# A change to a kernel

A Trainium2 kernel in raw Bass for eight cores. Each change is traced through the code before it is run; then its result is given, and at the end why.

## The inputs

From the reference program:

~~~python
D_MODEL = 1024
BATCH = 8
SEQ = 4096
DEPTH = 1
D_FF = 2816
D_A = D_MODEL
D_B = D_MODEL
GROUP = 128
CONV_A = 31
CONV_B = 3
EPS = 1e-6
SPLITS = (D_A, 2 * D_A, 2 * D_A + D_B, 2 * D_A + 2 * D_B, 2 * D_A + 3 * D_B, 2 * D_A + 3 * D_B + D_MODEL)
D_IN = 2 * D_A + 3 * D_B + 2 * D_MODEL
kernel_name = "macaron_gated_conformer_shortconv_hybrid"
def setup_inputs(seed: int = 0) -> dict:
    key = jax.random.key(seed)
    ks = jax.random.split(key, 24)
    f32 = jnp.float32
    def nrm(k, shape, fan_in):
        return jax.random.normal(k, shape, f32) * (fan_in ** -0.5)
    def gain(k, shape):
        return 1.0 + 0.01 * jax.random.normal(k, shape, f32)
    L = DEPTH
    return {
        "x": jax.random.normal(ks[0], (BATCH, SEQ, D_MODEL), f32),
        "ffn1_norm": gain(ks[1], (L, D_MODEL)),
        "ffn1_w_gate": nrm(ks[2], (L, D_MODEL, D_FF), D_MODEL),
        "ffn1_w_up": nrm(ks[3], (L, D_MODEL, D_FF), D_MODEL),
        "ffn1_w_down": nrm(ks[4], (L, D_FF, D_MODEL), D_FF),
        "mix_norm": gain(ks[5], (L, D_MODEL)),
        "w_in": nrm(ks[6], (L, D_MODEL, D_IN), D_MODEL),
        "a_dw_w": nrm(ks[7], (L, CONV_A, D_A), CONV_A),
        "a_dw_b": 0.01 * jax.random.normal(ks[8], (L, D_A), f32),
        "a_ln_g": gain(ks[9], (L, D_A)),
        "a_ln_b": 0.01 * jax.random.normal(ks[10], (L, D_A), f32),
        "a_w_out": nrm(ks[11], (L, D_A, D_MODEL), D_A),
        "b_conv_w": nrm(ks[12], (L, CONV_B, D_B), CONV_B),
        "b_w_out": nrm(ks[13], (L, D_B, D_MODEL), D_B),
        "w_o": nrm(ks[14], (L, D_MODEL, D_MODEL), D_MODEL),
        "ffn2_norm": gain(ks[15], (L, D_MODEL)),
        "ffn2_w_gate": nrm(ks[16], (L, D_MODEL, D_FF), D_MODEL),
        "ffn2_w_up": nrm(ks[17], (L, D_MODEL, D_FF), D_MODEL),
        "ffn2_w_down": nrm(ks[18], (L, D_FF, D_MODEL), D_FF),
        "final_norm": gain(ks[19], (D_MODEL,)),
    }
~~~

## The kernel

This version passes the check below. Parts that the changes do not touch are left out, as marked.

~~~python
import numpy as np
import concourse.bass as bass
import concourse.mybir as mybir
from contextlib import ExitStack
from concourse.bass_utils import run_bass_kernel_spmd
F32 = mybir.dt.float32
BF16 = mybir.dt.bfloat16
ALU = mybir.AluOpType
AF = mybir.ActivationFunctionType
N_CORES = 8
D = 1024
KC = 8
SEQ = 4096
W = 1024
NB = W // 512
NT = SEQ // W
FF = 2816
FC = FF // 128
DN = 11
CA = 31
CB = 3
HA = CA - 1
HB = CB - 1
EPS = 1e-6
V_FFN1, V_MIX, V_FFN2, V_FINAL = 0, 8, 16, 24
V_ADWB, V_ALNG, V_ALNB, V_ADW = 32, 40, 48, 56
V_BCW = V_ADW + 8 * CA
NV = V_BCW + 8 * CB
RING = 6 // NB
NSLOT = 6
NFP = 5
NSTG = 8
NSQ = 2
NABUF = 2
NCX = 1
NST = 8
NWB = 6
PHASES = [[(1, 1), (2, 1)], [(3, 1, 0), (0, 2)], [(3, 1, 1), (1, 2)], [(2, 2, 0), (2, 2, 1)], [(3, 2, 0), (3, 2, 1)]]
UNITS = [(0, 1)] + [u for ph in PHASES for u in ph]
LAST = UNITS[-1]
RESIDENT = [u for u in UNITS if u[:2] in ((0, 1), (NT - 1, 2))]
HALVED = [u[0] for n, ph in enumerate(PHASES) for u in ph[:1] if u[:2] == (n - 1, 2)]
def span(a):
    if isinstance(a, tuple) and len(a) == 3:
        return a[2] * 512, a[2] * 512 + 512
    return 0, W
def tile(a):
    return a[0] if isinstance(a, tuple) else a
def merged_key(t, e):
    return (t, 0, e) if t in HALVED else t
def parts(t, which):
    return [u for u in UNITS if u[:2] == (t, which)]
KINDS = [("gu1", FC), ("dn1", DN), ("hd", 8), ("tl", 12), ("gg", 8), ("yy", 8), ("oo", 4), ("gu2", FC), ("dn2", DN)]
PID = {}
for _k, _n in KINDS:
    for _i in range(_n):
        PID[_k, _i] = len(PID)
NSLAB = len(PID)
SLABW = 16 * 128
def write_at(pid_key):
    kind, i = pid_key
    if kind in ("gu1", "dn1"):
        return i % 2
    if kind == "gu2":
        return 1 if i % 3 == 2 else 0
    if kind == "dn2":
        return i % 2
    return 1
def _blocks(w, c):
    kc = w.shape[0] // 128
    return w[:, c * 128:(c + 1) * 128].reshape(kc, 128, 128)
def pack_weights(inp):
    win = inp["w_in"][0]
    seqs = {}
    for n in "12":
        wg, wu, wd = (inp["ffn%s_w_%s" % (n, p)][0] for p in ("gate", "up", "down"))
        seqs["gu" + n] = [blk for f in range(FC) for w in (wg, wu) for blk in _blocks(w, f)]
        seqs["dn" + n] = [blk for d in range(KC) for blk in _blocks(wd, d)]
    seqs["hd"] = [blk for j in range(8) for c in (j, 8 + j) for blk in _blocks(win, c)]
    seqs["tl"] = [blk for j in range(8) for c in (32 + j, 24 + j, 16 + j) for blk in _blocks(win, c)]
    seqs["gg"] = [blk for i in range(8) for c in (40 + i, 48 + i) for blk in _blocks(win, c)]
    seqs["yy"] = [blk for i in range(8) for w in (inp["a_w_out"][0], inp["b_w_out"][0]) for blk in _blocks(w, i)]
    seqs["oo"] = [blk for i in range(8) for blk in _blocks(inp["w_o"][0], i)]
    out = np.empty((NSLAB, 128, SLABW), np.float32)
    for (kind, i), n in PID.items():
        out[n] = np.concatenate(seqs[kind][16 * i:16 * i + 16], axis=1)
    return out
def pack_vecs(inp):
    v = np.zeros((128, NV), np.float32)
    def col(a):
        return np.asarray(a, np.float32).reshape(8, 128).T
    v[:, V_FFN1:V_FFN1 + 8] = col(inp["ffn1_norm"][0])
    v[:, V_MIX:V_MIX + 8] = col(inp["mix_norm"][0])
    v[:, V_FFN2:V_FFN2 + 8] = col(inp["ffn2_norm"][0])
    v[:, V_FINAL:V_FINAL + 8] = col(inp["final_norm"])
    v[:, V_ADWB:V_ADWB + 8] = col(inp["a_dw_b"][0])
    v[:, V_ALNG:V_ALNG + 8] = col(inp["a_ln_g"][0])
    v[:, V_ALNB:V_ALNB + 8] = col(inp["a_ln_b"][0])
    adw = np.asarray(inp["a_dw_w"][0], np.float32)
    v[:, V_ADW:V_ADW + 8 * CA] = adw.reshape(CA, 8, 128).transpose(2, 1, 0).reshape(128, 8 * CA)
    bcw = np.asarray(inp["b_conv_w"][0], np.float32)
    v[:, V_BCW:V_BCW + 8 * CB] = bcw.reshape(CB, 8, 128).transpose(2, 1, 0).reshape(128, 8 * CB)
    return v
MM = 216.0 * NB
SLACK = 400.0
COST_PE = {"f": 16 * MM, "d": 22 * MM, "head": 16 * MM, "tail": 24 * MM, "g": 16 * MM, "m": 16 * MM, "o": 8 * MM,
           "xs": MM, "ds": MM, "os": MM, "lp": 8 * MM}
_TT = (W + 145) / 0.96
_ST = (W + 207) / 0.96
COST_DVE = {"f": _TT, "d": _TT, "u": _ST, "um": _ST, "fin": _ST, "head": _TT, "tail": 2 * _TT + 2 * _ST + (W / 2 + 150) / 0.96,
            "l1": 3 * _TT, "l2": W * 6.4 + _TT, "ln": 2 * _TT, "m": 3 * _TT, "o": _TT, "rx": W * 6.4, "rd": W * 6.4, "ro": W * 6.4}
def plan():
    order = []
    pe = [0.0]
    dve = [0.0]
    taps = []
    heads = []
    late = []
    ready = {"um": -1, "ln": -1}
    def cost(table, kind, a):
        c = table.get(kind, 0.0)
        return c / 2 + (80.0 if table is COST_DVE else 0.0) if c and span(a) != (0, W) else c
    def put(kind, a, b=0):
        order.append((kind, a, b))
        pe[0] += cost(COST_PE, kind, a)
        if kind in COST_DVE:
            at = pe[0] if kind in COST_PE else 0.0
            dve[0] = max(dve[0], at) + cost(COST_DVE, kind, a)
    def tap():
        t, j, k = taps.pop(0)
        order.append(("tap", t, (j, k)))
        dve[0] += _ST
    def fill(until):
        dve[0] = max(dve[0], pe[0])
        while taps and dve[0] + _ST <= until + SLACK:
            tap()
    def head():
        if heads and len(taps) <= 12:
            t, j = heads[0]
            if ready["um"] >= t and (t == 0 or ready["ln"] >= 8 * (t - 1) + j):
                heads.pop(0)
                fill(pe[0] + COST_PE["head"])
                put("head", t, j)
                taps.extend((t, j, k) for k in range(1, CA))
    def flush():
        while late and late[0][0] <= 0:
            put(*late.pop(0)[1])
    def main(kind, a, b):
        fill(pe[0] + cost(COST_PE, kind, a))
        put(kind, a, b)
        for x in late:
            x[0] -= 1
        flush()
        head()
        pe[0] = max(pe[0], dve[0] - (RING - 1) * 8 * MM)
    def unit(u, nxt, same, um_for, fin_for, merged):
        first_xs = 3 if merged is None else 11
        every = 2 if merged is None else 1
        other = nxt is not None and nxt[:2] == u[:2] and same
        for f in range(FC):
            main("f", u, f)
            if merged is not None and f < 7:
                main("o", merged, f + 1)
                late.append([2, ("os", merged, f + 1)])
                if f == 6:
                    late.append([2, ("ro", merged, 0)])
            if fin_for is not None and 1 <= f < 9:
                put("fin", fin_for, f - 1)
            if u == (1, 1) and 2 <= f < 6:
                put("um", 0, 2 * f - 4)
                put("um", 0, 2 * f - 3)
                if f == 5:
                    ready["um"] = 0
            if other and 6 <= f < 14:
                put("u", nxt, f - 6)
            if nxt is not None and nxt[1] == 1 and nxt[2:] != (1,):
                if first_xs <= f < first_xs + 8 * every and (f - first_xs) % every == 0:
                    put("xs", nxt[0], (f - first_xs) // every)
                if f == 20:
                    put("rx", nxt[0])
        for d in range(KC):
            main("d", u, d)
            late.append([1, ("ds", u, d)])
            if d == KC - 1:
                late.append([1, ("rd", u, 0)])
            if same and not other:
                put("u", nxt, d)
            elif um_for is not None and d > 0:
                put("um", um_for, d - 1)
        if u == LAST:
            for x in late:
                x[0] = 0
            flush()
            for k in range(KC):
                put("fin", u, k)
    def mixer(t, nxt, um_for, fin_for):
        fill(pe[0] + COST_PE["tail"])
        put("tail", t, 0)
        if um_for is not None:
            put("um", um_for, KC - 1)
            ready["um"] = um_for
        for x in late:
            x[0] = 0
        flush()
        norm = {"la": 0, "lp": False, "l2": False, "ln": 0}
        def norm_step(forced):
            if norm["l2"]:
                for _ in range(3):
                    if norm["ln"] < KC:
                        put("ln", t, norm["ln"])
                        ready["ln"] = 8 * t + norm["ln"]
                        norm["ln"] += 1
            elif norm["lp"]:
                put("l2", t)
                norm["l2"] = True
            elif norm["la"] == KC:
                put("lp", t, 0)
                put("lp", t, 1)
                put("l1", t)
                norm["lp"] = True
            else:
                while forced and taps:
                    tap()
                whole = taps[0][1] if taps else KC
                for _ in range(4):
                    if norm["la"] < whole:
                        put("la", t, norm["la"])
                        norm["la"] += 1
        norm_step(False)
        for j in range(1, KC):
            main("tail", t, j)
            norm_step(j >= 3)
        main("g", t, 0)
        norm_step(True)
        for i in range(1, KC):
            main("g", t, i)
            norm_step(True)
            if fin_for is not None:
# ... lines 239 to 272 left out
    fin_for = merged = None
    for p, ph in enumerate(PHASES):
        if p == 0:
            heads.extend((0, j) for j in range(KC))
# ... lines 277 to 283 left out
        if p < NT:
# ... lines 285 to 288 left out
            if p + 1 < NT:
                heads.extend((p + 1, j) for j in range(KC))
            mixer(p, PHASES[p + 1][0], p + 1 if p + 1 < NT else None, fin_for)
            fin_for = None
            merged = None if p in HALVED else p
    return order
ORDER = plan()
U_BUF = {(0, 1): 1}
for _p, _ph in enumerate(PHASES):
    for _u in _ph:
        U_BUF[_u] = (_p + 1) % 2
# ... lines 300 to 308 left out
        self.freed = []
        self.fp = {}
        self.fp_freed = []
        self.sq = {}
        self.stg = {}
        self.stg_list = []
        self.stg_prev = []
        entry, counts, owner = 0, [0] * NSTG, [None] * NSTG
        self.store = {}
        self.stat_freed = []
        self.stat = {}
        self.root = {}
        for s in ORDER:
            kind, a, b = s
            n = num[s]
            frees = {"f": [("silu", n), ("act", n)], "d": [("h", n)], "head": [("th", n), ("glu", n)],
                     "tail": [("bx", n), ("cx", n), ("bact", n)], "g": [("tha", n), ("thb", n)],
                     "m": [("t1", n), ("t2", n)], "o": [("h2", n)]}.get(kind)
            if kind == "lp" and b == 0:
                frees = [("var", n // 2 + 1)]
            if frees:
                self.group[s] = len(self.freed)
                self.freed += [(sem[k], v) for k, v in frees]
            fps = {"f": [("act", n)], "head": [("glu", n)], "tail": [("cx", n), ("bact", n)],
                   "g": [("mm", n), ("mm", n)]}.get(kind)
            if fps:
                self.fp[s] = len(self.fp_freed)
                self.fp_freed += [(sem[k], v) for k, v in fps]
            if kind in ("xs", "ds", "os"):
                self.sq[s] = len(self.sq)
            if kind in ("rx", "rd", "ro"):
                self.root[s] = len(self.root) + 1
            if kind in ("xs", "ds", "os") and b == 0 or kind == "lp" and b == 0:
                self.stat[s] = len(self.stat_freed)
                if kind == "lp":
                    self.stat_freed.append((sem["mean"], n // 2 + 1))
                else:
                    self.stat_freed.append((sem["root"], len(self.root) + 1))
            staged = kind in ("xs", "um", "fin") or kind in ("u", "d") and a not in RESIDENT or kind == "o"
            if kind in ("xs", "um") and a == 0 or kind == "fin" and a in RESIDENT:
                staged = False
            if staged:
                wide = (span(a)[1] - span(a)[0]) // 512
                if entry % NSTG + wide > NSTG:
                    entry += 1
                e = entry % NSTG
                entry += wide
                counts[e] += 16
                self.stg[s] = (e, wide, counts[e])
                self.stg_list.append(s)
                self.stg_prev.append([o for n, o in enumerate(owner[e:e + wide]) if o is not None and (n == 0 or o != owner[e])])
                for n in range(wide):
                    owner[e + n] = s
            if kind == "d" and a[:2] != (NT - 1, 2) or kind == "fin" and a != LAST or kind == "o" and tile(a) != NT - 1:
                self.store[s] = len(self.store)
        self.slabs = []
        self.slab = {}
        self.released = []
        at = {}
        self.pos = {}
        for i, s in enumerate(ORDER):
            self.pos[s] = i
        for s in ORDER:
            kind, a, b = s
            if kind in ("f", "d"):
                keys = [("gu%d" % a[1], b)] if kind == "f" else [("dn%d" % a[1], c) for c in range(22 * b // 16, (22 * b + 21) // 16 + 1)]
                own = (kind, a)
            elif kind == "head":
                keys, own = [("hd", b)], (kind, a)
            elif kind == "tail":
                keys, own = [("tl", c) for c in range(24 * b // 16, (24 * b + 23) // 16 + 1)], (kind, a)
            elif kind in ("g", "m"):
                keys, own = [("gg" if kind == "g" else "yy", b)], (kind, a)
            elif kind == "o":
                keys, own = [("oo", b // 2)], (kind, a)
            else:
                continue
            end = {"f": "up", "d": "down", "head": "av", "tail": "bb", "g": "gb", "m": "yb", "o": "out"}[kind]
            for key in keys:
                if (own, key) not in at:
                    at[own, key] = len(self.slabs)
                    self.slabs.append(key)
                    self.released.append(None)
                n = at[own, key]
                self.slab[s, key] = n
                self.released[n] = (sem[end], num[s], s)
        used, self.casts, self.backs, self.landing, self.wb = {}, [], [], [], {}
        cnt = {}
        self.wb_of = {}
        for n, key in enumerate(self.slabs):
            c = used.get(key, 0)
            used[key] = c + 1
            cast = c <= write_at(key)
            self.casts.append(cast)
            slot = (n % NSLOT, cast)
            cnt[slot] = cnt.get(slot, 0) + 16
            self.landing.append(cnt[slot])
            if c == write_at(key) and key in self.slabs[n + 1:]:
                self.wb[n] = len(self.wb)
                self.wb_of[key] = self.wb[n]
        self.load_at = {}
        for n in range(len(self.slabs)):
            i = 0 if n < NSLOT else self.pos[self.released[n - NSLOT][2]]
            self.load_at.setdefault(i, []).append(n)
        self.back_at = {}
        first = {}
        for key, n in self.slab.items():
            first.setdefault(n, self.pos[key[0]])
        for n in self.wb:
            self.back_at.setdefault(first[n], []).append(n)
        self.stage_at = {}
        at = 0
        for m, s in enumerate(self.stg_list):
            i = max([self.pos[o] + 1 for o in self.stg_prev[m]] + [self.pos[o] + 12 for o in self.sources(s)] + [0])
            at = max(at, min(i, self.pos[s]))
            self.stage_at.setdefault(at, []).append(m)
    def sources(self, s):
        kind, a, b = s
        if kind == "um" or kind == "o":
            return [("d", u, b) for u in parts(tile(a), 1)]
        if kind in ("u", "d") and a[1] == 2:
            return [("o", merged_key(a[0], e), b) for e in (a[2:] if a[0] in HALVED else (0,))]
        if kind == "fin":
            return [("d", a, b)]
        return []
SEMS = ["gate", "up", "silu", "act", "down", "h", "av", "ag", "th", "hin", "hout", "tap0", "glu", "tap", "bxp", "bcp", "bb",
        "bx", "cin", "cout", "cx", "v", "bact", "ga", "gb", "tha", "thb", "ya", "yb", "t1", "t2", "mm", "out", "h2",
        "sq", "stat", "root", "rstd", "u", "um", "fin", "la", "lp", "mean", "msq", "var", "lvar", "lroot", "lrs", "nmr", "lmul", "ladd", "aact",
        "ones", "zero", "hist", "vec", "half"]
def build():
    nc = bass.Bass("TRN2", target_bir_lowering=False)
    xT = nc.dram_tensor("xT", [NT, KC, 128, W], F32, kind="ExternalInput").ap()
    wpack = nc.dram_tensor("wpack", [NSLAB, 128, SLABW], F32, kind="ExternalInput").ap()
    vecs_d = nc.dram_tensor("vecs", [128, NV], F32, kind="ExternalInput").ap()
    outT = nc.dram_tensor("outT", [NT, KC, 128, W], F32, kind="ExternalOutput").ap()
    wbf = nc.dram_tensor("wbf", [NSLAB, 128, SLABW], BF16).ap()
    hs = nc.dram_tensor("hs", [NT, KC, 128, W], F32).ap()
    with ExitStack() as st:
        def sb(name, shape, dt):
            return st.enter_context(nc.sbuf_tensor(name, shape, dt))
        ub = [sb("ub%d" % i, [128, KC, W], BF16) for i in range(2)]
        reg = sb("reg", [128, 24, W], BF16)
        acc = sb("acc", [128, KC, W], F32)
        abuf = [sb("abuf%d" % i, [128, HA + W], F32) for i in range(NABUF)]
        cxb = [sb("cx%d" % i, [128, HB + W], F32) for i in range(NCX)]
        ahist = sb("ahist", [128, KC, HA], F32)
        bhist = sb("bhist", [128, KC, HB], F32)
        stage = sb("stg", [128, NSTG * 512], F32)
        sq = [sb("sq%d" % i, [128, W], BF16) for i in range(NSQ)]
        fp = [sb("fp%d" % i, [128, W], F32) for i in range(NFP)]
        rsX = sb("rsX", [128, W], F32)
        rsM = [sb("rsM%d" % i, [128, W], F32) for i in range(2)]
        rs2 = sb("rs2", [128, W], F32)
        vecs = sb("vecs_sb", [128, NV], F32)
        ones = sb("ones", [128, 128], BF16)
        slots = [sb("wslot%d" % i, [128, SLABW], BF16) for i in range(NSLOT)]
        ring = [st.enter_context(nc.psum_tensor("ps%d" % i, [128, W], F32)) for i in range(RING)]
        statp = [st.enter_context(nc.psum_tensor("pst%d" % i, [128, W], F32)) for i in range(2 // NB)]
        S = {k: st.enter_context(nc.semaphore("s_" + k)) for k in SEMS}
        s_load = [st.enter_context(nc.semaphore("s_load%d" % i)) for i in range(NSLOT)]
        s_cast = [st.enter_context(nc.semaphore("s_cast%d" % i)) for i in range(NSLOT)]
        s_stage = [st.enter_context(nc.semaphore("s_stage%d" % i)) for i in range(NSTG)]
        s_store = [st.enter_context(nc.semaphore("s_store%d" % i)) for i in range(NST)]
        s_out = st.enter_context(nc.semaphore("s_final"))
        s_back = [st.enter_context(nc.semaphore("s_back%d" % i)) for i in range(NWB)]
        s_x0 = [st.enter_context(nc.semaphore("s_x%d" % i)) for i in range(KC)]
        T = Tables(S)
        num = T.num
        H = W // 2
        act = [reg[:, f, :] for f in range(FC)]
        bact = [reg[:, j, :] for j in range(8)]
        aact = [reg[:, 8 + j, :] for j in range(8)]
        mm = [reg[:, 16 + j, :] for j in range(8)]
        nmr = reg[:, 16:18, :].rearrange("p a b -> p (a b)").bitcast(F32)
        lnr = reg[:, 18:20, :].rearrange("p a b -> p (a b)").bitcast(F32)
        def landed(n):
            return (s_cast if T.casts[n] else s_load)[n % NSLOT], T.landing[n]
        def stored(s):
            n = T.store[s]
            return s_store[n % NST], 16 * (n // NST + 1)
        def written(key):
            n = T.wb_of[key]
            return s_back[n % NWB], 16 * (n // NWB + 1)
        def staged(s):
            e, _, count = T.stg[s]
            return s_stage[e], count
        def chunk(s):
            e, wide, _ = T.stg[s]
            return stage[:, e * 512:(e + wide) * 512]
        def wblk(n, c):
            return slots[n % NSLOT][:, (c % 16) * 128:(c % 16 + 1) * 128]
        def col(c):
            return vecs[:, c:c + 1]
        def rs_of(s):
            kind, a, _ = s
            lo, hi = span(a)
            if kind == "rx":
                return rsX[:]
            if kind == "ro":
                return rs2[:, lo:hi]
            return (rsM[a[0] % 2] if a[1] == 1 else rs2)[:, lo:hi]
        def rs_for(s):
            kind, a, _ = s
            lo, hi = span(a)
            if kind == "um":
                return rsM[a % 2][:]
            if kind == "fin":
                return rs2[:, lo:hi]
            return (rsX if a[1] == 1 else rs2)[:, lo:hi]
        def root_for(s):
            kind, a, _ = s
            if kind == "um":
                return ("rd", parts(a, 1)[-1], 0)
            if kind == "fin":
                return ("rd", a, 0)
            return ("rx", a[0], 0) if a[1] == 1 else ("ro", merged_key(*(a + (0,))[::2]), 0)
        def scaled(s):
            kind, a, _ = s
            if kind == "rx":
                return S["u"], num["u", parts(a, 1)[-1], 7]
            if kind == "ro":
                return S["u"], num["u", parts(tile(a), 2)[-1] if tile(a) == a else (a[0], 2, a[2]), 7]
            return (S["um"], num["um", a[0], 7]) if a[1] == 1 else (S["fin"], num["fin", a, 7])
        def roots_before(s):
            found = []
            for half in range(*span(s[1]), 512):
                prev = [o for o in ORDER[:T.pos[s]] if o[0] in ("rx", "rd", "ro") and span(o[1])[0] <= half < span(o[1])[1]
                        and rs_of(o).tensor.name == rs_of(s).tensor.name]
                if prev and prev[-1] not in found:
                    found.append(prev[-1])
            return found
        def ps(g):
            return ring[g % RING]
        def strips(t):
            return [t[:, e * 512:(e + 1) * 512] for e in range(NB)]
        def tensor_program(pe):
            def block(out, lhs, rhs, first, last, a=None):
                lo, hi = span(a)
                for e in range(lo, hi, 512):
                    r = pe.matmul(out[:, e:e + 512], lhsT=lhs, rhs=rhs[:, e:e + 512], start=first, stop=last)
                return r
            def eight(out, n, base, rhs, a=None):
                for k in range(KC):
                    r = block(out, wblk(n, base + k), rhs[k], k == 0, k == KC - 1, a)
                return r
            def warm(n):
                for _ in range(n):
                    pe.matmul(ring[RING - 1][:, 0:512], lhsT=ones[:], rhs=act[0][:, 0:512], start=True, stop=True)
            pe.wait_ge(S["ones"], 1)
            pe.wait_ge(S["zero"], 1)
            warm(8)
            for s in ORDER:
                kind, a, b = s
                if kind == "f":
                    n = T.slab[s, ("gu%d" % a[1], b)]
                    u = [ub[U_BUF[a]][:, k, :] for k in range(KC)]
                    g = T.group[s]
                    pe.wait_ge(*landed(n))
                    if g >= RING:
                        pe.wait_ge(*T.freed[g - RING])
                    if b == 0:
                        for k in range(KC):
                            pe.wait_ge(S["u"], num["u", a, k])
                            r = block(ps(g), wblk(n, k), u[k], k == 0, k == KC - 1, a)
                    else:
                        r = eight(ps(g), n, 0, u, a)
                    r.then_inc(S["gate"], 1)
                    if g + 1 >= RING:
                        pe.wait_ge(*T.freed[g + 1 - RING])
                    eight(ps(g + 1), n, 8, u, a).then_inc(S["up"], 1)
                elif kind == "d":
                    g = T.group[s]
                    pe.wait_ge(*T.freed[g - RING])
                    for f in range(FC):
                        c = 22 * b + f
                        n = T.slab[s, ("dn%d" % a[1], c // 16)]
                        if f == 0 or c % 16 == 0:
                            pe.wait_ge(*landed(n))
                        if b == 0 and (f == 0 or f > 18):
                            pe.wait_ge(S["act"], num["f", a, max(f, 18)])
                        r = block(ps(g), wblk(n, c), act[f], f == 0, f == FC - 1, a)
                    r.then_inc(S["down"], 1)
                elif kind in ("xs", "ds", "os"):
                    if s in T.stat and T.stat[s]:
                        pe.wait_ge(*T.stat_freed[T.stat[s] - 1])
                    pe.wait_ge(S["sq"], T.sq[s] + 1)
                    block(statp[0], ones[:], sq[T.sq[s] % NSQ][:], b == 0, b == KC - 1, a).then_inc(S["stat"], 1)
                    if kind == "xs" and a == 0 and b % 2 == 1:
                        warm(2 if b < 7 else 10)
                elif kind == "head":
                    n = T.slab[s, ("hd", b)]
                    u = [ub[a % 2][:, k, :] for k in range(KC)]
                    g = T.group[s]
                    pe.wait_ge(*landed(n))
                    if b == 0:
                        pe.wait_ge(S["um"], num["um", a, 7])
                    pe.wait_ge(*T.freed[g - RING])
                    eight(ps(g), n, 8, u).then_inc(S["ag"], 1)
                    pe.wait_ge(*T.freed[g + 1 - RING])
                    eight(ps(g + 1), n, 0, u).then_inc(S["av"], 1)
                elif kind == "tail":
                    u = [ub[a % 2][:, k, :] for k in range(KC)]
                    g = T.group[s]
                    for part, name in enumerate(("bxp", "bcp", "bb")):
                        pe.wait_ge(*T.freed[g + part - RING])
                        for k in range(KC):
                            c = 24 * b + 8 * part + k
                            n = T.slab[s, ("tl", c // 16)]
                            if k == 0:
                                pe.wait_ge(*landed(n))
                            r = block(ps(g + part), wblk(n, c), u[k], k == 0, k == KC - 1)
                        r.then_inc(S[name], 1)
                elif kind == "lp":
                    s0 = ("lp", a, 0)
                    g = T.group[s0]
                    if b == 0:
                        pe.wait_ge(*T.freed[g - RING])
                        pe.wait_ge(*T.stat_freed[T.stat[s] - 1])
                    for j in range(4 * b, 4 * b + 4):
                        pe.wait_ge(S["la"], 2 * num["la", a, j])
                        block(statp[0], ones[:], mm[j], j == 0, j == 7)
                        r = block(ps(g), ones[:], aact[j], j == 0, j == 7)
                    r.then_inc(S["lp"], 1)
                elif kind == "g":
                    n = T.slab[s, ("gg", b)]
                    u = [ub[a % 2][:, k, :] for k in range(KC)]
                    g = T.group[s]
                    pe.wait_ge(*landed(n))
                    pe.wait_ge(*T.freed[g - RING])
                    eight(ps(g), n, 0, u).then_inc(S["ga"], 1)
                    pe.wait_ge(*T.freed[g + 1 - RING])
                    eight(ps(g + 1), n, 8, u).then_inc(S["gb"], 1)
                elif kind == "m":
                    n = T.slab[s, ("yy", b)]
                    g = T.group[s]
                    pe.wait_ge(*landed(n))
                    if b == 0:
                        pe.wait_ge(S["aact"], num["ln", a, 7])
                        pe.wait_ge(S["bact"], num["tail", a, 7])
                    pe.wait_ge(*T.freed[g - RING])
                    eight(ps(g), n, 0, aact).then_inc(S["ya"], 1)
                    pe.wait_ge(*T.freed[g + 1 - RING])
                    eight(ps(g + 1), n, 8, bact).then_inc(S["yb"], 1)
                elif kind == "o":
                    n = T.slab[s, ("oo", b // 2)]
                    g = T.group[s]
                    pe.wait_ge(*landed(n))
                    pe.wait_ge(*T.freed[g - RING])
                    for k in range(KC):
                        if b == 0 and (k == 0 or k > 5):
                            pe.wait_ge(S["mm"], num["m", tile(a), max(k, 5)])
                        r = block(ps(g), wblk(n, 8 * (b % 2) + k), mm[k], k == 0, k == KC - 1, a)
                    r.then_inc(S["out"], 1)
        def scalar_program(ac):
            ac.dma_start(out=vecs[:], in_=vecs_d).then_inc(S["vec"], 16)
            for k in (1, 3, 5, 7):
                ac.dma_start(out=acc[:, k, :], in_=xT[0, k]).then_inc(s_x0[k], 16)
            for s in ORDER:
                kind, a, b = s
                n = num[s]
                if kind in ("xs", "ds", "os"):
                    i = T.sq[s]
                    lo, hi = span(a)
                    if kind == "xs":
                        if a == 0:
                            ac.wait_ge(s_x0[b], 16)
                            src = acc[:, b, :]
                        else:
                            ac.wait_ge(*staged(s))
                            src = chunk(s)
                    elif kind == "ds":
                        d = ("d", a, b)
                        ac.wait_ge(S["h"], num[d])
                        src = acc[:, b, lo:hi] if a in RESIDENT else chunk(d)
                    else:
                        o = ("o", a, b)
                        ac.wait_ge(S["h2"], num[o])
                        src = acc[:, b, lo:hi] if tile(a) == NT - 1 else chunk(o)
                    if i >= NSQ:
                        ac.wait_ge(S["stat"], i - NSQ + 1)
                    ac.activation(out=sq[i % NSQ][:, lo:hi], in_=src, func=AF.Square).then_inc(S["sq"], 1)
                elif kind in ("rx", "rd", "ro"):
                    x = {"rx": "xs", "rd": "ds", "ro": "os"}[kind]
                    lo, hi = span(a)
                    for p in roots_before(s):
                        ac.wait_ge(*scaled(p))
                    ac.wait_ge(S["stat"], T.sq[x, a, 7] + 1)
                    ac.activation(out=rs_of(s), in_=statp[0][:, lo:hi], func=AF.Sqrt, bias=EPS, scale=1.0).then_inc(S["root"], 1)
                elif kind == "f":
                    i = T.fp[s]
                    lo, hi = span(a)
                    if i >= NFP:
                        ac.wait_ge(*T.fp_freed[i - NFP])
                    ac.wait_ge(S["gate"], n)
                    ac.activation(out=fp[i % NFP][:, lo:hi], in_=ps(T.group[s])[:, lo:hi], func=AF.Silu).then_inc(S["silu"], 1)
                elif kind == "head":
                    i = T.fp[s]
                    buf = abuf[(n - 1) % NABUF]
                    ac.wait_ge(*T.fp_freed[i - NFP])
                    ac.wait_ge(S["ag"], n)
                    ac.activation(out=fp[i % NFP][:], in_=ps(T.group[s])[:], func=AF.Tanh, scale=0.5).then_inc(S["th"], 1)
                    if n > NABUF:
                        ac.wait_ge(S["tap"], HA * (n - NABUF))
                        ac.wait_ge(S["tap0"], n - NABUF)
                    if a == 0:
                        ac.wait_ge(S["hist"], 1)
                    else:
                        ac.wait_ge(S["hout"], n - KC)
# ... lines 717 to 767 left out
        def last_unit(t):
            return PHASES[t][-1]
        def vector_program(ve):
            ve.memset(ones[:], 1.0 / D).then_inc(S["ones"], 1)
# ... lines 772 to 922 left out
        def before_unit(u, f):
            i = UNITS.index(u)
            p = [n for n, ph in enumerate(PHASES) if u == ph[0]]
            if p and p[0] > 0:
                t = p[0] - 1
                return (S["yb"], num["m", t, 7]) if f == 0 else (S["out"], num["o", merged_key(t, 1), 7])
            if i == 0 or f > 0 or UNITS[i - 1][:2] == u[:2]:
                return None
            return S["down"], num["d", UNITS[i - 1], 7]
        def u_after(u):
            i = UNITS.index(u)
            p = [n for n, ph in enumerate(PHASES) if u == ph[0]]
            if p and p[0] > 0:
                return S["gb"], num["g", p[0] - 1, 7]
            if UNITS[i - 1][:2] == u[:2]:
                return u_after(UNITS[i - 1])
            return S["up"], num["f", UNITS[i - 1], FC - 1]
        def um_after(t):
            return (0, 1) if t == 0 else PHASES[t - 1][-1]
        def gpsimd_program(po):
            for i, s in enumerate(ORDER):
# ... lines 944 to 1041 left out
~~~

## The check

Each version is built for the chip and then run in the instruction-level simulator with its race detector on. The run must end, and the outputs must be finite and agree with the reference within bounds. A version can fail by a data race, a semaphore race, a deadlock, NaN or inf, wrong values, a read of memory that it has not written, or a refusal by the build. The simulator fills memory that was never written with NaN and refuses most reads of bytes that still belong to an earlier tile. The race detector takes semaphore waits and drains, with what follows from them, as order. Queue order serves between TensorE's matmuls and transposes, except in the row-tile case below; on another engine it does not order a compute instruction's write after an earlier compute instruction's read, whatever the distance. It also counts as data races, when nothing orders them, two engines on one PSUM bank and 32-partition quadrant, reads included; two matmuls from different row tiles of one tiling mode into one bank and quadrant; and two Pool instructions in which different Q7 cores both read or both write the same 16 partitions, the cores being counted from each operand's start partition. A wait on an engine's compute instruction covers its earlier compute instructions. Most reads of SBUF or PSUM bytes last written under another tensor's name are refused, padding included.

## Change 1, to the kernel above

~~~diff
--- before.py
+++ after.py
@@ -35,7 +35,7 @@
 NCX = 1
 NST = 8
 NWB = 6
-PHASES = [[(1, 1), (2, 1)], [(3, 1, 0), (0, 2)], [(3, 1, 1), (1, 2)], [(2, 2, 0), (2, 2, 1)], [(3, 2, 0), (3, 2, 1)]]
+PHASES = [[(1, 1), (2, 1)], [(3, 1)], [(0, 2)], [(1, 2)], [(2, 2), (3, 2)]]
 UNITS = [(0, 1)] + [u for ph in PHASES for u in ph]
 LAST = UNITS[-1]
 RESIDENT = [u for u in UNITS if u[:2] in ((0, 1), (NT - 1, 2))]
~~~

### Trace

1. The diff has one hunk, which rewrites `PHASES`. Units (3,1), (2,2) and (3,2) lose their half splits, and (3,1), (0,2), (1,2) each become the only unit of phases 1, 2 and 3. Phase 4 becomes [(2,2),(3,2)]. It touches `UNITS`, `HALVED`, `U_BUF`, every `ORDER` table, the root buffers `rs2`/`rsM`, `statp`, and the waits on `u`, `root`, `stat`, `gb`.

2. Derived constants. `HALVED` asks for a first unit equal to (n-1,2). The firsts are (1,1), (3,1), (0,2), (1,2), (2,2), against (0,2), (1,2), (2,2), (3,2) for n=1..4, so none match and `HALVED` is []; it was [2,3]. By `merged = None if p in HALVED else p`, merged is 0, 1, 2, 3 for phases 1 to 4. `RESIDENT` holds (0,1) and (3,2), and `LAST` is (3,2).

3. Are the `ub` buffers still disjoint? `(_p + 1) % 2` gives 1, 0, 1, 0, 1, and mixer p reads `ub[a % 2]`. Mixer 2 reads ub[0] while unit (0,2) sits in ub[1]. Unit (1,2) is in ub[0], which tile 2's g reads first; `u_after` returns `S["gb"], num["g", p[0] - 1, 7]`, here g(2,7). The buffers stay disjoint provided that wait is used; its caller is in the omitted part.

4. Does `rsM` survive? rd(3,1) writes rsM[1], last written by rd(1,1), whose readers um(1) are put in the d loop of (2,1) and in mixer(0), before. This closes through `scaled` returning `S["um"], num["um", a[0], 7]`.

5. `rs2` is a single buffer for `ro` and for `rd` of second-FFN units. Who writes it in phase 1? Unit (3,1) carries merged 0; at f=6 `late.append([2, ("ro", merged, 0)])` puts ro(0) into rs2. u(0,2) reads it for the next phase's first unit, gated by g(1,7). rd(3,1) goes to rsM[1], so nothing intervenes. This phase closes.

6. Phase 2: unit (0,2) carries merged 1. ro(1) is put around f=8, after waiting for u(0,2),7, which is earlier. rs2 now holds tile 1's root, whose readers are u((1,2),0..7), by `root_for`: `("ro", merged_key(...), 0)`. At d=7 of the same unit comes `late.append([1, ("rd", u, 0)])`, flushed at the latest in mixer(2) after tail 0. rd(0,2) also targets rs2, since a[1] is 2.

7. What does rd(0,2) wait on? `roots_before` finds ro(1) as the last root in rs2. `scaled(ro(1))` gives `S["u"], num["u", parts(1,2)[-1], 7]`, that is u((1,2),7). ScalarE executes `ac.wait_ge(*scaled(p))` before its Sqrt and its `root` increment. In the old schedule ro(1) came in a first-FFN unit, and u(1,2) was put in that unit's d loop, before the next second-FFN rd; now it is not.

8. When can u((1,2),7) run? It overwrites ub[0], which PE reads through g(2,7); `u_after` names that gb count. So it needs PE to finish g(2,7). The lines in gpsimd_program that issue this wait are left out, but `u_after` is printed, and the buffer reuse requires the same order.

9. Can PE reach g(2,7) while ScalarE waits? In mixer(2), norm_step(True) runs from j=3: it empties the taps, and la reaches 8 by the second forced step. The third puts `lp`, so lp(2,0) is in `ORDER` no later than about tail 5, ahead of g(2,7). PE's lp at b=0 runs `pe.wait_ge(*T.stat_freed[T.stat[s] - 1])`. The preceding stat entry is ds((0,2),0), since neither xs nor os falls between them. Its entry is `(sem["root"], len(self.root) + 1)`, the count of rd(0,2).

10. The cycle closes: PE at lp(2,0) waits for root of rd(0,2); ScalarE at rd(0,2) waits for u((1,2),7); that waits for gb of g(2,7); that follows lp(2,0) on PE. ScalarE runs its program in order, so nothing behind rd(0,2), such as later activations, can help either. No timing changes this.

11. Could u((1,2)) be placed earlier in the omitted lines of plan? Even so, its gate is gb of g(2,7), because (1,2) is now the first unit of phase 3, so placement does not break the cycle.

12. Remaining places. Phase 3 repeats the pattern: ro(2) in unit (1,2), then rd(1,2) waiting for u((2,2),7), gated by g(3,7). Phase 4 closes, since (3,2) follows (2,2) in one phase and u((3,2)) is put in the d loop before rd(2,2). Staging counts and `before_unit` keys resolve for whole units: `num["o", merged_key(t,1),7]` becomes key t, which exists. Allocated tensor sizes do not depend on `PHASES`.

13. Weighing: the certain fault is the cycle in mixer(2), met before any output comparison. The waits that cause it are also what keep rs2 from being overwritten early, so no wrong values or data race on rs2 precede it. A build refusal in omitted plan lines is possible but nothing printed points to one. The forecast is a hang.

Verdict before the run: it deadlocks (chance of passing: 3 in 100).

### Result

The version deadlocked.

~~~text
DeadlockException: Deadlock detected!
simulate(): machine quiescent with 5 timeline(s) still parked — deadlock:
  Core 0: DVE waits for ACT, ACT waits for DVE.
  Core 0: DVE is stuck at I-20394 (EventSemaphore, just before kernel.py:803): s_root (Sem136) is 10 and must be >= 11. ACT I-16878 (Activation, kernel.py:696) would add 1, but comes 2 instructions after I-16876, where ACT is stuck; 5 more instructions would add to it.
  Core 0: ACT is stuck at I-16876 (EventSemaphore, just before kernel.py:696): s_u (Sem138) is 40 and must be >= 48. DVE I-20788 (TensorScalarPtr, kernel.py:836) would add 1, but comes 394 instructions after I-20394, where DVE is stuck; 23 more instructions would add to it.
  Core 0: PL is stuck at I-22482 (EventSemaphore, just before kernel.py:969): s_fin (Sem140) is 0 and must be >= 1. DVE I-20602 (TensorScalarPtr, kernel.py:836) would add 1, but comes 208 instructions after I-20394, where DVE is stuck; 31 more instructions would add to it.
  Core 0: PE is stuck at I-9460 (EventSemaphore, just before kernel.py:548): s_bx (Sem117) is 17 and must be >= 18. ACT I-16897 (Activation, kernel.py:734) would add 1, but comes 21 instructions after I-16876, where ACT is stuck; 14 more instructions would add to it.
  Core 0: SP is stuck at I-23625 (EventSemaphore, just before kernel.py:987): s_bb (Sem116) is 18 and must be >= 19. PE I-9513 (Matmult, kernel.py:548) would add 1, but comes 53 instructions after I-9460, where PE is stuck; 13 more instructions would add to it.
~~~

## Trying a fix

Steps 7 to 10 found it: ACT at rd(0,2) needs `s_u` 48, u((1,2),7), and has 40; DVE needs `s_root` 11 from that rd. PE is already held in tile 2's tail, at `s_bx` 18. A repair can separate `ro`'s root from `rd`'s; `rsX` is free after u(3,1).

~~~diff
--- before.py
+++ after.py
@@ -506,5 +506,5 @@
                 return rsX[:]
             if kind == "ro":
-                return rs2[:, lo:hi]
+                return rsX[:, lo:hi]
             return (rsM[a[0] % 2] if a[1] == 1 else rs2)[:, lo:hi]
         def rs_for(s):
@@ -515,5 +515,5 @@
             if kind == "fin":
                 return rs2[:, lo:hi]
-            return (rsX if a[1] == 1 else rs2)[:, lo:hi]
+            return rsX[:, lo:hi]
         def root_for(s):
             kind, a, _ = s
~~~

`roots_before` now finds no earlier root in `rs2` for rd(0,2), and fin units for later ones; each ro in `rsX` waits for u of the preceding unit, which is already scheduled. Writer and reader move together and no space is added. The risk is a left-out line that names `rs2`, or a second fault in mixers 2 and 3 that the hang hid, such as heads or staging under single-unit phases. Chance of passing: 80 in 100.

The patched version passed the check.

The pass confirms that the split of the two roots cures the fault. It gives `ro` 0 one wait more, for u((3,1),7) as the last reader of `rx` 3 in `rsX`, a unit whose gate matmuls already wait for its `u`. The patched version was not run on a chip. Change 1 and its schedule stay whole, and the same two lines mend the repeat in phase 3.

"each ro in `rsX` waits for u of the preceding unit" is false: it waits for `u` of the unit that carries it, as `ro` 1 in (0,2) waits for u((0,2),7). The risk named in left-out lines did not show.

## Why change 1 failed

The rule: a root's write waits for the last reader of the root before it in the same buffer, by `roots_before` and `scaled`, and ScalarE takes its program in order. That reader must therefore be reachable without the write.

In the passing kernel the consumer unit of an `ro` was second in the phase, or the tile was in `HALVED`, so its `u` preceded the next `rd` into `rs2`. Change 1 put (1,2) first in its own phase, so its `u` comes behind the `rd` of (0,2), which now follows `ro` 1 in `rs2`. The deciding rule is in the code's waits: a chip would hang too (not run).

The trace in hindsight. The trace's forecast of a hang was right. Steps 6 and 7 decided it.

Step 10, "PE at lp(2,0) waits for root of rd(0,2)": PE never got there. It stopped earlier, in tile 2's tail, on a count that the stuck ScalarE owes. The reported cycle is DVE with ScalarE alone; PE is a victim.

Step 8, "lines in gpsimd_program that issue this wait", is a guess at left-out lines; the message names DVE for the next `s_u` increment, behind DVE's own stop. The reported cycle thus does not need `gb` at all.

The repeat in phase 3 (step 12) was never reached by the failing version; the patched version removes that sharing too and passed.

To carry over. When a schedule table is reordered, recompute for each shared root buffer which earlier root's last reader the next write waits for, and check that this reader can be reached without that write, given the order that each engine follows.
